# A change to a kernel

A Trainium2 kernel in Tile. Each change is traced through the code before it is run; then its result is given, and at the end why.

## The inputs

From the reference program:

~~~python
D_MODEL = 1024
BATCH = 1
SEQ = 512
DEPTH = 2
MLA_HEADS = 8
MLA_NOPE = 64
MLA_ROPE = 32
MLA_V = 64
MLA_Q_RANK = 768
MLA_KV_RANK = 256
DSA_HEADS = 4
DSA_DIM = 64
IDX_HEADS = 8
IDX_DIM = 32
DSA_TOPK_MAX = 256
RET_HEADS = 4
RET_DK = 64
RET_DV = 64
RET_CHUNK = 128
D_FF = 4 * D_MODEL
ROPE_THETA = 10000.0
EPS = 1e-6
Q_BLOCK = 128
MIX_WIDTH = MLA_HEADS * MLA_V + DSA_HEADS * DSA_DIM + RET_HEADS * RET_DV
MLA_COLS = (MLA_Q_RANK, MLA_KV_RANK, MLA_ROPE)
DSA_COLS = (DSA_HEADS * DSA_DIM, DSA_DIM, DSA_DIM, IDX_HEADS * IDX_DIM, IDX_DIM, IDX_HEADS)
RET_COLS = (RET_HEADS * RET_DK, RET_HEADS * RET_DK, RET_HEADS * RET_DV, RET_HEADS * RET_DV)
SPLITS = MLA_COLS + DSA_COLS + RET_COLS
IN_WIDTH = sum(SPLITS)
kernel_name = 'hymba_mla_dsa_retention_block'
_drawn_inputs = setup_inputs
def setup_inputs(seed: int = 0) -> dict:
    key = jax.random.key(seed)
    ks = jax.random.split(key, 16)
    def nrm(k, shape, scale):
        return jax.random.normal(k, shape, jnp.float32) * scale
    def gain(k, shape):
        return 1.0 + 0.05 * jax.random.normal(k, shape, jnp.float32)
    return {
        'x': nrm(ks[0], (BATCH, SEQ, D_MODEL), 1.0),
        'g_mix': gain(ks[1], (DEPTH, D_MODEL)),
        'w_in': nrm(ks[2], (DEPTH, D_MODEL, IN_WIDTH), D_MODEL ** -0.5),
        'g_q': gain(ks[3], (DEPTH, MLA_Q_RANK)),
        'w_uq': nrm(ks[4], (DEPTH, MLA_Q_RANK, MLA_HEADS * (MLA_NOPE + MLA_ROPE)), MLA_Q_RANK ** -0.5),
        'g_kv': gain(ks[5], (DEPTH, MLA_KV_RANK)),
        'w_ukv': nrm(ks[6], (DEPTH, MLA_KV_RANK, MLA_HEADS * (MLA_NOPE + MLA_V)), MLA_KV_RANK ** -0.5),
        'g_ret': gain(ks[7], (DEPTH, RET_HEADS * RET_DV)),
        'w_out': nrm(ks[8], (DEPTH, MIX_WIDTH, D_MODEL), MIX_WIDTH ** -0.5),
        'g_mlp': gain(ks[9], (DEPTH, D_MODEL)),
        'w_ff1': nrm(ks[10], (DEPTH, D_MODEL, D_FF), D_MODEL ** -0.5),
        'w_ff2': nrm(ks[11], (DEPTH, D_FF, D_MODEL), D_FF ** -0.5),
        'g_final': gain(ks[12], (D_MODEL,)),
    }
def setup_inputs(seed=0):
    import zlib
    import numpy as np
    out = dict(_drawn_inputs(seed))
    spreads = {}
    factors = {'g_q': 8.0, 'g_kv': 3.972, 'g_ret': 2.814}
    for name, (base, spread) in spreads.items():
        noise = np.random.default_rng([zlib.crc32(name.encode()), seed]).standard_normal(out[name].shape)
        drawn = base * np.exp(spread * noise) if base else spread * noise
        out[name] = __import__('jax').numpy.asarray(drawn.astype(out[name].dtype))
    for name, factor in factors.items():
        out[name] = (out[name] * factor).astype(out[name].dtype)
    return out
~~~

## The kernel

This version passes the check below. Parts that the changes do not touch are left out, as marked.

~~~python
from collections import deque
from contextlib import nullcontext
import numpy as np
import concourse.bass as bass
import concourse.tile as tile
from concourse import mybir
from concourse._compat import with_exitstack
F32 = mybir.dt.float32
FR = mybir.dt.float32r
BF = mybir.dt.bfloat16
AF = mybir.ActivationFunctionType
ALU = mybir.AluOpType
AX = mybir.AxisListType
P = 128
T = 512
NB = 4
DEPTH = 2
KD = 8
KP = 16
EPS = 1e-6
LAG = 4
GB = 13
TABB = 2
PB = 6
WB = 4
WRB = 4
OPT_O = 2
WARM = 14
E_ADD = 'v'
RD = 'dd'
NFULL = 6
NPE1 = 3
NPE2 = 7
NEMIT = 4
H0 = 'ap'
L0 = 'v'
W2K = 2
SQ = 'aavaavaa'
OPT_X = 0
OPT_T = 0
E_SS = 'p'
E_ROT = 'pv'
E_RCP = "v"
E_MSK = 'p'
OPT_D = 1
OPT_S = 0
OPT_R = 0
MHI = 'aaap'
MLO = 'vp'
ORDER = 'qi0 rg0 qi1 tk ix1 ix2 F rq0 ix3 rk0 rq1 r1 t2 r1 r1 t3 rk1 t4 rg1 aq1 r1 r1 aq0 F t2 t2 F F F F F t2 F F kv0 kv1 F F t1 F F r2 cq0 t2 t2 r1 r1 cq1 r4 kvf kvc t2 cq2 cq3 t5 r7 cq4 t1 t4 r16 t4 t2 cq5 r12 F F r6 r12 t1 F r2 v0 r16 r14 F r14 r9 cqf r2 t4 mk F t2 r1 r2 cqc r2 r2 r3 F t1 r11 rr0 t1 t4 t4 q0 r4 k1 t5 F k0 t2 r4 F t2 r2 q1 t4 r6 t4 r2 F t10 t10 t3 t4 m0 r2 r6 t2 r5 m1 r3 r2 r1 t3 t2 t5 a0 a1 t2 k2 t4 t4 dm t7 t4 r10 r1 t9 rr1 r1 t7 t3 r2 t4 a2 q2 a3 q3 t3 r3 m2 r7 t6 r10 r2 d2 t5 d3 d0 t15 d1 k3 t4 t2 r2 t2 t1 t3 m3 v1 a4 t8 t1 a6 F t3 r2 t4 t59 t2 r1 t6 r2 a7 r2 t3 t1 t3 a5 t2 t3 F r1 F r3 r2 r10 F r2 F'
PRI = {'fin': 0, 'w': 99, 'e': 59, 't': -225, 'rope': 0, 'split': 133, 'q': -16, 'qm': 0, 'rr': 0, 'v': 5, 'k': 0, 'att': 0, 'pv': 0, 'done': -70, 'ret': -44, 'st': 65, 'x': 0, 'tab': -20, 'cq': 0, 'tok': 15, 'idx': 0, 'dm': 8, 'rg': 0, 'km': 0, 'qi': 0, 'aq': 0}
TOPK = 128
NEG = -1e30
GONE = -3e38
IDX_SCALE = (8 ** -0.5) * (32 ** -0.5)
A_SCALE = 96 ** -0.5
B_SCALE = 64 ** -0.5
G_MIX, G_MLP, G_Q, G_KV, G_RET, G_LAYER = 0, 8, 16, 22, 24, 26
G_FIN = DEPTH * G_LAYER
T_64, T_32, T_M, T_RQ, T_RK = 0, 1, 2, 3, 5
@with_exitstack
def trunk_kernel(ctx, tc, xT, gains, win, wtk, wuq, wukv, wout, wff1, wff2, tabs, cf, cb, outT):
    nc = tc.nc
    PS = bass.MemoryType.PSUM
    one = ctx.enter_context(tc.tile_pool(name="one", bufs=1))
    sb = ctx.enter_context(tc.tile_pool(name="sb", bufs=1))
    pp = ctx.enter_context(tc.tile_pool(name="pp", bufs=1, space=PS))
    dp = ctx.enter_context(tc.tile_pool(name="dp", bufs=1, space=bass.MemoryType.DRAM))
    xd = [dp.tile([P, T], F32, name=f"xd{k}") for k in range(KD)]
    count = {"n": 0, "w": 0}
    def hp(k):
        return tc.high_priority(PRI[k]) if PRI[k] else nullcontext()
    def nm(s):
        count["n"] += 1
        return f"{s}_{count['n']}"
    def S(tag, bufs, shape=None, dt=F32):
        return sb.tile(shape or [P, T], dt, tag=tag, bufs=bufs, name=nm(tag))
    def g_(dt=F32, shape=None):
        return S("g", GB, shape, dt)
    spare = []
    def pair(tag, bufs, dt=FR):
        t = S(tag, bufs, [P, 2, T], dt)
        return t[:, 0], t[:, 1]
    def x_():
        if not spare:
            spare.extend(pair("x", 4, F32))
        return spare.pop(0)
    def x2():
        return pair("x", 4)
    def u2():
        return pair("u", 8)
    def qk_():
        return S("qk", 8, [P, 2, T], FR)
    def p_():
        return S("p", PB, [P, 2, T], FR)
    def v_(shape, dt=FR):
        return S("v", 2, shape, dt)
    weights_spare = []
    def pf_():
        if not weights_spare:
            t = S("p", PB, [P, 2, T])
            weights_spare.extend((t[:, 0], t[:, 1]))
        return weights_spare.pop(0)
    def tiny(w, tag="tiny", bufs=8, dt=F32):
        return sb.tile([P, w], dt, tag=tag, bufs=bufs, name=nm(tag))
    def mm_ps():
        return pp.tile([P, T], F32, tag="mm", bufs=3, name=nm("mm"))
    def sc_ps():
        return pp.tile([P, T], F32, tag="sc", bufs=3, name=nm("sc"))
    def o_ps():
        return pp.tile([P, T], F32, tag="o", bufs=2, name=nm("o"))
    def R(ap):
        return ap.bitcast(F32)
    def tt(eng, op, out, a, b):
        (nc.vector if eng == "v" else nc.gpsimd).tensor_tensor(out, a, b, op=op)
    def mm(out, lhsT, rhs, start, stop):
        return nc.tensor.matmul(out, lhsT, rhs, start=start, stop=stop)
    def mm3(out, ah, al, bh, bl, start, stop):
        mm(out, ah, bh, start, False)
        mm(out, ah, bl, False, False)
        return mm(out, al, bh, False, stop)
# ... lines 122 to 125 left out
        ps = sc_ps()
        nc.tensor.matmul(ps, warm[:, :P], warm, start=True, stop=True)
    gn = one.tile([P, G_FIN + 8], F32, name="gn")
# ... lines 129 to 138 left out
    cft = one.tile([P, 512], F32, name="cft")
    nc.sync.dma_start(cft, cf)
    ident, m01, blk = cft[:, 0:128], cft[:, 128:384], cft[:, 384:512]
    cbt = one.tile([P, 512], BF, name="cbt")
# ... lines 143 to 146 left out
    ones = one.tile([P, 1], F32, name="ones")
    nc.gpsimd.memset(ones, 1.0)
    epst = one.tile([P, 1], F32, name="epst")
    nc.gpsimd.memset(epst, EPS)
    def gcol(i):
        return gn[:, i : i + 1]
    mode = {"hi": "a", "lo": "v"}
    def copy_fr(out, src, eng):
        if eng == "a":
            return nc.scalar.activation(out, src, AF.Copy)
        if eng == "p":
            return nc.gpsimd.tensor_scalar(out, src, 1.0, 1.0, op0=ALU.mult, op1=ALU.mult)
        return nc.vector.tensor_copy(out, src)
    def wchunk(src, width, parts=2):
        with hp("w"):
            raw = S("wr", WRB, [P, 1024])[:, :width]
            nc.sync.dma_start(raw, src)
            return wsplit(raw, width, parts)
    def wsplit(raw, width, parts):
        res = []
        w = width // parts
        for c in range(parts):
            hi, lo = S("wh", WB, None, FR)[:, :w], S("wl", WB, None, FR)[:, :w]
            rc = raw[:, c * w : (c + 1) * w]
            n = count["w"]
# ... lines 172 to 181 left out
    def product(ch, kk, acts, cols=slice(0, T), out=None):
        out = mm_ps() if out is None else out
        per = len(kk) // len(ch)
        for j, k in enumerate(kk):
            ah, al = acts[k]
            h, l = ch[j // per]
            js = slice(j % per * P, j % per * P + P)
            order[j] = mm3(out[:, cols], h[:, js], l[:, js], ah[:, cols], al[:, cols], j == 0, j == len(kk) - 1)
        return out
    def gemm(wsrc, kk, acts, raw=None):
        parts = 2 if len(kk) > 2 else 1
        ch = wchunk(wsrc, len(kk) * P, parts) if raw is None else wsplit(raw, len(kk) * P, parts)
        return product(ch, kk, acts)
    def split(src, hi, lo, eng="a"):
        copy_fr(hi, src, eng)
        nc.vector.tensor_sub(lo, src, R(hi))
    def newton(y, v):
        a = tiny(y.shape[1])
        nc.vector.tensor_mul(a, y, y)
        nc.vector.scalar_tensor_tensor(a, a, -0.5, v, op0=ALU.mult, op1=ALU.mult)
        nc.vector.scalar_tensor_tensor(y, a, 1.5, y, op0=ALU.add, op1=ALU.mult)
    def rstd(ps, dim, r2=None):
        w = ps.shape[1]
        v, y = tiny(w), tiny(w)
        if r2 is None:
            nc.scalar.activation(y, ps, AF.Ln, scale=1.0 / dim, bias=epst)
            nc.vector.tensor_scalar(v, ps, 1.0 / dim, EPS, op0=ALU.mult, op1=ALU.add)
        else:
            nc.vector.scalar_tensor_tensor(v, ps, 1.0 / dim, r2, op0=ALU.mult, op1=ALU.mult)
            nc.scalar.activation(y, v, AF.Ln, bias=epst)
            nc.vector.tensor_scalar(v, v, EPS, None, op0=ALU.add)
        nc.scalar.activation(y, y, AF.Exp, scale=-0.5)
        newton(y, v)
        return y
    def stats(ss, dim, r2=None):
        with hp("st"):
            ps = sc_ps()
            for b in range(NB):
                mm(ps[:, b : b + 1], ss[:, b * P : (b + 1) * P], ones, True, True)
            return rstd(ps[:, :4], dim, r2)
    def bcast(y, out):
        with hp("st"):
            ps = sc_ps()
            for b in range(NB):
                nc.tensor.transpose(ps[:, b * P : (b + 1) * P], y[:, b : b + 1].to_broadcast([P, P]), ident)
            nc.scalar.activation(out, ps, AF.Copy)
    def sumsq_add(ss, src, first, last=False):
        if first:
            nc.scalar.activation(ss, src, AF.Square)
        else:
            s = g_()
            nc.scalar.activation(s, src, AF.Square)
            tt("v" if OPT_S and last else E_SS, ALU.add, ss, ss, s)
    order = {}
    def after(key):
        return tc.issue_after(order[key].ins) if key in order else nullcontext()
    def make_u(xk, gc):
        uh, ul = u2()
        order["uh"] = nc.scalar.activation(uh, xk, AF.Copy, scale=gc)
        order["ul"] = nc.vector.scalar_tensor_tensor(ul, xk, gc, R(uh), op0=ALU.mult, op1=ALU.subtract)
        return uh, ul
    def table(i):
        with hp("tab"):
            t = S("tab", TABB, [P, 2, T])
            with after("aug") if OPT_T else nullcontext():
                nc.sync.dma_start(t, tabs[i])
            return t[:, 0], t[:, 1]
    def zz_():
        return S("p", PB, [P, 2, T], F32)
    def rope(zz, tab, swaps):
        with hp("rope"):
            z, zs = zz[:, 0], zz[:, 1]
            ct, st = tab
            for dst, src in swaps:
                nc.sync.dma_start(zs[dst], z[src])
            tt(E_ROT[0], ALU.mult, z, z, ct)
            tt(E_ROT[1], ALU.mult, zs, zs, st)
            tt(E_ADD, ALU.add, z, z, zs)
            return z
# ... lines 261 to 269 left out
    def push(f):
        pend.append(f)
        while len(pend) > LAG:
            pend.popleft()()
    def flush():
        while pend:
            pend.popleft()()
    def pv_step(key, i, terms, done):
        with hp("pv"):
            q0 = P * min(i, 2)
            if len(terms) == 1:
                if i == 0:
                    pvs[key] = o_ps()
                o = pvs[key]
                nc.tensor.matmul(o[:, q0:], *terms[0], start=i == 0, stop=i == NB - 1, skip_group_check=True)
                if i == NB - 1:
                    done(o)
                return
# ... lines 288 to 290 left out
            for n, (v, p) in enumerate(terms):
                mm(o[:, q0:], v, p, i + n == 0, False)
            if i == NB - 1:
                mm(o, *tail, False, True)
                done(o)
    def recip(y, s):
        nc.scalar.activation(y, s, AF.Ln)
        nc.scalar.activation(y, y, AF.Exp, scale=-1.0)
        tt(E_RCP, ALU.mult, s, s, y)
    ws = [[dp.tile([P, 2, 2, T], F32, name=f"ws{l}_{j}") for j in range(KP // 2)] for l in range(DEPTH)]
    early, late = slice(256, 512), slice(0, 256)
    def half_squares(xv, n, cols):
        t = [g_(F32, [P, 2, 256]) for _ in range(2)]
        for i in range(2):
            nc.scalar.activation(t[i], xv[2 * n + i][:, :, cols], AF.Square)
        nc.vector.tensor_add(t[0], t[0], t[1])
        return t[0]
    def half_stats(sums):
        with hp("st"):
            ps = sc_ps()
            for n, s in enumerate(sums):
                for m in range(2):
                    for b in range(2):
                        nc.tensor.matmul(ps[:, b : b + 1], s[:, m, b * P : (b + 1) * P], ones,
                                         start=n + m + b == 0, stop=n + m == 2, skip_group_check=True)
            return rstd(ps[:, :2], 1024)
    def half_bcast(y, ps):
        for b in range(2):
            nc.tensor.transpose(ps[:, b * P : (b + 1) * P], y[:, b : b + 1].to_broadcast([P, P]), ident)
    class NextLayer:
        def __init__(self, g0):
            self.g0 = g0
            self.u = self.rtok = self.rb = None
        def tile(self, xv, q, m, cols):
            if self.u is None:
                self.u = [u2() for _ in range(KD)]
                self.rtok, self.rb = tiny(4, "rtok", 2), g_()
            k = 2 * q + m
            uh, ul = self.u[k]
            gc = gcol(self.g0 + G_MIX + k)
            src = xv[q][:, m, cols]
            nc.scalar.activation(uh[:, cols], src, AF.Copy, scale=gc)
            nc.vector.scalar_tensor_tensor(ul[:, cols], src, gc, R(uh[:, cols]), op0=ALU.mult, op1=ALU.subtract)
        def finish(self, xv, cols, sums):
            y = half_stats(sums)
            b0 = cols.start // P
            nc.vector.tensor_copy(self.rtok[:, b0 : b0 + 2], y)
            with hp("st"):
                ps = sc_ps()[:, :256]
                half_bcast(y, ps)
                nc.scalar.activation(self.rb[:, cols], ps, AF.Copy)
    class Output:
        def tile(self, xv, q, m, cols):
            pass
        def finish(self, xv, cols, sums):
            y = half_stats(sums)
            rb = sc_ps()[:, :256]
            half_bcast(y, rb)
            for q in range(4):
                t = g_(F32, [P, 2, 256])
                for m in range(2):
                    nc.vector.scalar_tensor_tensor(t[:, m], xv[q][:, m, cols], gcol(G_FIN + 2 * q + m), rb,
                                                   op0=ALU.mult, op1=ALU.mult)
                    (nc.sync if m == 0 else nc.scalar).dma_start(outT[2 * q + m][:, cols], t[:, m])
    def mlp(l, xv, u, rb, nxt):
        act = []
        def up(f):
            if f % 2 == 0:
                tag = (("qk", 8), ("p", PB), ("tab", TABB))[0 if f < 16 else 1 if f < 28 else 2]
                act.append(S(*tag, [P, 2, T]))
            ps = gemm(wff1[l, f], k8, u)
            r = g_()
            nc.vector.scalar_tensor_tensor(r, ps, 0.0, rb, op0=ALU.max, op1=ALU.mult)
            nc.scalar.activation(act[f // 2][:, f % 2], r, AF.Square)
        def prep_first(i):
            with hp("w"):
# ... lines 367 to 369 left out
                a, b = ([w[:, :T], w[:, T:]] for w in t)
                d, sm = g_(), S("sm", 1, [P, 2, T])
                nc.vector.tensor_sub(d, a[0], b[1])
                for h, w in enumerate((a, b)):
                    nc.vector.tensor_add(sm[:, h], w[0], w[1])
                nc.sync.dma_start(ws[l][i // 2][:, :, i % 2], sm)
                nc.vector.tensor_add(t[0], t[0], t[1])
                w = v_([P, 2, 3, T])
                nc.scalar.activation(w[:, 0, 1:], t[0].rearrange("p (h n) -> p h n", h=2), AF.Copy)
                nc.vector.tensor_sub(w[:, 1, 1:], t[0].rearrange("p (h n) -> p h n", h=2), R(w[:, 0, 1:]))
# ... lines 380 to 387 left out
            nc.vector.tensor_sub(c[:, 1, :256], c[:, 0, :256], c[:, 1, :256])
            h1, h2, l2 = g_(FR, two), g_(FR, two), g_(FR, two)
            nc.scalar.activation(h1[:, 0], f1[:, 0], AF.Copy)
            nc.vector.tensor_sub(h1[:, 1], f1[:, 0], R(h1[:, 0]))
# ... lines 392 to 395 left out
        held = {}
        stock, turn = [], [0]
        def slot():
            n = turn[0] % 32
            turn[0] += 1
            if n in (28, 29, 30, 31):
                return g_(FR)
            if n % 20 < 8:
                return S("wh" if n % 2 == 0 else "wl", WB, None, FR)
            if not stock:
                t = v_([P, 6, T])
                stock.extend(t[:, j] for j in range(6))
            return stock.pop(0)
        def split_act(i, cols):
            h, o = (slot().rearrange("p (m n) -> p m n", m=2) for _ in range(2))
            c = act[i][:, :, cols]
            nc.scalar.activation(h, c, AF.Copy)
            nc.vector.tensor_sub(o, c, R(h))
            held[i] = h, o
        def operand(i, e):
            return tuple(t[:, e] for t in held[i])
        def weights(j, what, alloc):
            t = S("wr", WRB, [P, 2, T])
            with hp("w"):
                if what in ("a11", "a22"):
                    s = what == "a22"
                    nc.sync.dma_start(t, wff2[l, 2 * j : 2 * j + 2, s][:, :, T * s : T * s + T].rearrange("k p n -> p k n"))
                else:
                    nc.sync.dma_start(t, ws[l][j][:, what == "s2"])
                wh, wl = alloc(), alloc()
                nc.scalar.activation(wh, t, AF.Copy)
                nc.vector.tensor_sub(wl, t, R(wh))
            return [(wh[:, e], wl[:, e]) for e in range(2)]
        def in_u():
            return S("u", 8, [P, 2, T], FR)
        def in_qk():
            return S("qk", 8, [P, 2, T], FR)
        def mul(outs, w, f, i, ms=range(4)):
            (wh, wl), (fh, fl) = w, f
            for m in ms:
                for n, (a, b) in enumerate(((wh, fh), (wh, fl), (wl, fh))):
                    nc.tensor.matmul(outs[m][0], a[:, m * P : m * P + P], b, start=i == 0 and outs[m][1] and n == 0,
                                     stop=i == KP - 1 and n == 2, skip_group_check=True)
        def both(outs, j, what, alloc, e):
            w = weights(j, what, alloc)
            for n in range(2):
                mul(outs, w[n], operand(2 * j + n, e), 2 * j + n)
        def packed(banks):
            return [(banks[m // 2][:, m % 2 * 256 : m % 2 * 256 + 256], m % 2 == 0) for m in range(4)]
        def evac(banks, *targets):
            with hp("e"):
                for q in range(2):
                    for blk, cols, sign in targets:
                        o = xv[2 * q + blk][:, :, cols]
                        b = banks[q].rearrange("p (m n) -> p m n", m=2)
                        (nc.vector.tensor_add if sign > 0 else nc.vector.tensor_sub)(o, o, b)
        first = {}
        forms = {}
        def mul_first(i):
            for b, (wh, wl, fh, fl) in zip("167", forms.pop(i)):
                mul(packed(first[b]), (wh, wl), (fh, fl), i)
        for f in range(4 * KD):
            up(f)
            if f % 2:
                i = f // 2
                forms[i] = prep_first(i)
                if i == 0:
                    first.update({"1": [sc_ps(), sc_ps()], "6": [sc_ps(), o_ps()], "7": [o_ps(), mm_ps()]})
                elif i < KP - 1:
                    mul_first(i - 1)
# ... lines 466 to 469 left out
        mul_first(KP - 2)
        homes = [S("sm", 1, [P, 2, T], FR), S("wr", WRB, [P, 2, T], FR)]
        both(o3, 0, "a11", lambda: homes.pop(0), 0)
        mul_first(KP - 1)
# ... lines 474 to 511 left out
        for j in range(4, 8):
            w4[j] = weights(j, "a22", in_qk)
            if j == 5:
                for q in range(4):
                    for m in range(2):
                        nxt.tile(xv, q, m, early)
# ... lines 518 to 522 left out
        for m in range(4):
# ... lines 524 to 529 left out
            for blk in range(2):
                nxt.tile(xv, m // 2 * 2 + blk, m % 2, late)
# ... lines 532 to 535 left out
    for l in range(DEPTH):
        G0 = l * G_LAYER
        mode.update(hi=MHI, lo=MLO)
        begun, ready = {}, {}
        if l == 0:
# ... lines 541 to 550 left out
            for k in range(KD):
                h, w = ch[k // 4]
                js = slice(k % 4 * P, k % 4 * P + P)
                mm3(out, h[:, js], w[:, js], *u[k], k == 0, k == KD - 1)
                for b in range(NB):
                    nc.tensor.matmul(sums[:, b : b + 1], squares[k][:, b * P : (b + 1) * P], ones,
                                     start=k + b == 0, stop=k == KD - 1, skip_group_check=True)
# ... lines 558 to 560 left out
            with hp("st"), after("wh"), after("wl"):
                y = rstd(sums[:, :NB], 1024)
            nc.vector.tensor_copy(rtok, y)
            rb = g_()
# ... lines 565 to 571 left out
        def win_tile(n):
            if l == 0 and n in begun:
                return begun[n]
            if n in begun:
                ch, out = begun[n]
                return product(ch, k8, u, late, out)
            if n in ready:
                return product(ready[n], k8, u)
            return gemm(win[l, n], k8, u)
        def scaled(ps, z):
            with hp("e"):
                nc.vector.tensor_mul(z[:, 0] if len(z.shape) == 3 else z, ps, rb)
            return z
        z = rope(scaled(win_tile(0), zz_()), table(T_M), mixed)
        kmh, kml, kmd = S("km", 3, None, FR), S("km", 3, None, FR), S("km", 3, None, FR)
        split(z, kmh, kml)
        nc.sync.dma_start(R(kmd[0:64]), R(kmh[0:64]))
        nc.sync.dma_start(R(kmd[64:128]), R(kml[0:64]))
        kst = g_(FR, [96, T])
        nc.sync.dma_start(R(kst[0:32]), R(kmh[96:128]))
        nc.sync.dma_start(R(kst[32:64]), R(kmh[96:128]))
        nc.sync.dma_start(R(kst[64:96]), R(kml[96:128]))
        nc.gpsimd.memset(R(kmh[96:97]), -1.0)
        tab = table(T_32)
        qst = {}
        def qi_tile(t):
            z = rope(scaled(win_tile(1 + t), zz_()), tab, half)
            qh, ql = g_(FR), g_(FR)
            split(z, qh, ql)
            if not qst:
                qst["s"] = v_([96, 2, 4, 384])
            s = qst["s"][:, t]
            nc.sync.dma_start(R(s[0:32]), R(qh[:, P:]))
            nc.sync.dma_start(R(s[32:64]), R(ql[:, P:]))
            nc.sync.dma_start(R(s[64:96]), R(qh[:, P:]))
            qst[t] = s
        vt = []
        wtoks = []
        def token_tiles():
            vall = v_([P, 4 * T])
            vd = S("vd", 1, [P, NB, P])
            vr = vall.rearrange("p (b h s d) -> p b h s d", b=NB, h=4, s=2)
            vt.extend((vd, None, vall.rearrange("p (b h d) -> p b h d", b=NB, h=4)))
            nc.gpsimd.memset(vd[:, :, 0:64], 1.0)
            wtok = tiny(32, "wtok", 1)
            wtoks.append(wtok)
            tps = [mm_ps(), mm_ps(), o_ps(), o_ps()]
            for c in range(3):
                nk = min(3, KD - 3 * c)
                for j, (h_, l_) in enumerate(wchunk(wtk[l, c][:, : nk * 328], nk * 328, nk)):
                    k = 3 * c + j
                    ah, al = u[k]
                    for b in range(NB):
                        bs = slice(b * P, (b + 1) * P)
                        mm3(tps[b][:, :328], ah[:, bs], al[:, bs], h_, l_, k == 0, k == KD - 1)
            for b in range(NB):
                o = tps[b]
                z = g_()
# ... lines 630 to 638 left out
                split(zv, vr[:, b, :, 0], vr[:, b, :, 1])
        mix = [(None, None)] * 8
        fill_top, fill_ret = deque(), deque()
        maskadd = [cq256, None, None, None]
        accs = [None] * NB
        def index_scores(j):
            n = P * (j + 1)
# ... lines 646 to 658 left out
        def top_round(j):
            with hp("t"):
                m8 = tiny(8, "m8", 6)
                nc.vector.max(m8, accs[j])
                nc.vector.match_replace(out=accs[j], in_to_replace=m8, in_values=accs[j], imm_value=GONE)
        def top_mask(j):
            ma = S(f"ma{j}", 1, [P, P * (j + 1)], BF)
            nc.vector.tensor_scalar(ma, accs[j], -2e38, NEG, op0=ALU.is_gt, op1=ALU.mult)
            maskadd[j] = ma
        for _ in range(TOPK // 8):
            for j in range(1, NB):
                fill_top.append((top_round, j))
        for j in range(1, NB):
            fill_top.append((top_mask, j))
        def filler(n_top, n_ret):
            for q, n in ((fill_top, n_top), (fill_ret, n_ret)):
                for _ in range(n):
                    if q:
                        f, *a = q.popleft()
                        f(*a)
# ... lines 679 to 681 left out
        def rq_tile(pr, base, tb):
            z = rope(scaled(win_tile(base + pr), zz_()), table(tb + pr), odd)
            a = qk_()
            lows = (x_() if base == 3 else g_()).bitcast(FR)
            if RD[base == 3] == "d":
                hi = g_(FR)
                split(z, hi, lows)
                for e in range(2):
# ... lines 690 to 702 left out
        def ret_score(pr, e, i):
            (rq, rql), (rk, _) = rqk[3, pr], rqk[5, pr]
            rows = slice(64 * e, 64 * e + 64)
            q0 = P * min(i, 2)
            n = T - q0
            ps = sc_ps()[:, :n]
            ks = slice(i * P, (i + 1) * P)
            mm(ps, rk[:, e, ks], rq[:, e, q0:], True, False)
            mm(ps, rk[rows, e, ks], rql[rows, q0:], False, True)
            pt = p_()[:, :, :n]
            ph, pl = pt[:, 0], pt[:, 1]
# ... lines 714 to 719 left out
        def ret_done(pr, e, o):
            with hp("ret"):
# ... lines 722 to 745 left out
                split(rt, mh, ml)
                mix[6 + pr] = (mh, ml)
        dq = {}
        def aq_tile(t):
            with hp("aq"):
                a = (qk_(), qk_())
                dq[t] = a
                nc.gpsimd.memset(R(a[1][64:96]), 0.0)
                z = rope(scaled(win_tile(9 + t), zz_()), table(T_64), half)
                qh, ql = g_(FR), g_(FR)
                split(z, qh, ql)
                nc.sync.dma_start(R(a[0][0:64]), R(qh))
                nc.sync.dma_start(R(a[0][64:128]), R(qh))
                nc.sync.dma_start(R(a[1][0:64]), R(ql))
# ... lines 760 to 771 left out
                sgs[pr] = sg
        class LowRank:
            def __init__(self, n0, cnt, gc, dim):
                self.n0, self.cnt, self.gc, self.dim = n0, cnt, gc, dim
                self.raws = {}
                self.s2 = None
            def tile(self, t):
                if t == 0:
                    self.s2 = S("ss", 1)
                ps = win_tile(self.n0 + t)
                z = x_()
                nc.scalar.activation(z, ps, AF.Copy)
                sumsq_add(self.s2, z, t == 0, t == self.cnt - 1)
                self.raws[t] = z
            def direct(self, t, alloc):
                if t == 0:
                    self.s2 = S("ss", 1)
                ps = win_tile(self.n0 + t)
                h_, l_ = alloc()
                gc = gcol(self.gc + t)
                with hp("cq"):
                    nc.scalar.activation(h_, ps, AF.Copy, scale=gc)
                    nc.vector.scalar_tensor_tensor(l_, ps, gc, R(h_), op0=ALU.mult, op1=ALU.subtract)
                sumsq_add(self.s2, ps, t == 0, t == self.cnt - 1)
                return h_, l_
            def factor(self):
                r2 = tiny(4)
                nc.vector.tensor_mul(r2, rtok, rtok)
                y = stats(self.s2, self.dim, r2)
                f = tiny(4)
                nc.vector.tensor_mul(f, y, rtok)
                self.fb = g_()
                bcast(f, self.fb)
            def convert(self, alloc):
                res = []
                for t in range(self.cnt):
                    z = self.raws[t]
                    nc.vector.scalar_tensor_tensor(z, z, gcol(self.gc + t), self.fb, op0=ALU.mult, op1=ALU.mult)
                    h_, l_ = alloc(FR), alloc(FR)
                    split(z, h_, l_, "a")
                    res.append((h_, l_))
                return res
        for pr in range(2):
            for e in range(2):
                for i in range(NB):
                    fill_ret.append((ret_score, pr, e, i))
        kv = LowRank(11, 2, G0 + G_KV, 256)
        cq = LowRank(13, 6, G0 + G_Q, 768)
        kvn, uq = [], []
        aug = [96, 32]
        rrow = [slice(64, 96), slice(0, 32)]
        krows = [slice(0, 97), slice(0, 128)]
        prow = [slice(0, 96), slice(0, 128)]
        mk = []
        mq = {}
        def mla_keys():
            mk.extend((qk_(), qk_()) for _ in range(2))
            for e in range(2):
                if e:
                    nc.gpsimd.memset(R(mk[e][0][32:64]), 0.0)
                    nc.gpsimd.memset(R(mk[e][1][32:64]), 0.0)
                nc.gpsimd.memset(R(mk[e][0][aug[e] : aug[e] + 1]), -1.0)
                for i, km in enumerate((kmh, kml)):
                    for pr in range(2):
                        nc.sync.dma_start(R(mk[e][i][rrow[e], pr]), R(km[64:96]))
        vv = {}
        wk = {}
        def round_v(rd):
            with hp("v"):
                v = v_([P, NB, 2, 192], F32)
                for pr in range(2):
                    nc.gpsimd.memset(v[:, :, pr, 64:128], 1.0)
                vv[rd] = v
                ((wkh, wkl),) = wchunk(wukv[l, rd][:, 512:], 512, 1)
                for b in range(NB):
                    ps = mm_ps()[:, :256]
                    for k in range(2):
                        ah, al = kvn[k]
                        vs = slice(k * 256, 256 + k * 256)
                        mm3(ps, ah[:, b * P : (b + 1) * P], al[:, b * P : (b + 1) * P], wkh[:, vs], wkl[:, vs],
                            k == 0, k == 1)
                    dst = v[:, b].rearrange("p r (e d) -> p r e d", e=3)[:, :, 0:3:2]
                    nc.scalar.activation(dst, ps.rearrange("p (r e d) -> p r e d", r=2, e=2), AF.Copy)
        def round_rope(rd):
            with hp("rr"):
                zz = zz_()
                ps = gemm(wuq[l, 4 + rd], range(6), uq)
                nc.vector.tensor_mul(zz[:, 0], ps, cq.fb)
                z = rope(zz, table(T_32), half)
                rh, rl = g_(FR), g_(FR)
                split(z, rh, rl)
                wk[rd] = (rh, rl)
        def pair_k(gp):
            with hp("k"):
                rd, pr = divmod(gp, 2)
                psk = gemm(wukv[l, rd][:, pr * 256 : pr * 256 + 256], range(2), kvn)
                for e in range(2):
                    rows = slice(64 * e, 64 * e + 64)
                    split(psk[rows], mk[e][0][rows, pr], mk[e][1][rows, pr])
        def pair_q(gp):
            with hp("q"):
                rd, pr = divmod(gp, 2)
                ps = gemm(wuq[l, gp], range(6), uq)
                psq = g_()
                with hp("e"):
                    nc.vector.tensor_mul(psq, ps, cq.fb)
                for e in range(2):
                    mq[gp, e] = q = u2()
                    for i in range(2):
                        if e:
                            nc.gpsimd.memset(R(q[i][32:64]), 0.0)
                        nc.sync.dma_start(R(q[i][rrow[e]]), R(wk[rd][i][2 * pr + e : 128 : 4]))
                for e in range(2):
                    rows = slice(64 * e, 64 * e + 64)
                    q = mq[gp, e]
                    split(psq[rows], q[0][rows], q[1][rows])
        def pair_max(gp):
            with hp("qm"):
                rd, pr = divmod(gp, 2)
                mtp = tiny(8)
                for e in range(2):
                    q = mq[gp, e]
                    kr = prow[e]
                    ps = sc_ps()
                    for j in range(2):
                        o = ps[:, 256 * j : 256 * j + 256]
                        mm(o, q[0][kr, j * P : (j + 1) * P], mk[e][0][kr, pr, :256], True, False)
                        if j == 0:
                            mm(o, idb, cq256, False, True)
                        else:
                            mm(o[:, P:], idb, cq256[:, :P], False, True)
                    nc.vector.tensor_reduce(mtp[:, 4 * e : 4 * e + 2],
                                            ps.rearrange("p (j k) -> p j k", j=2), axis=AX.X, op=ALU.max)
                    for j in (2, 3):
                        n = P * (j + 1)
                        ps = sc_ps()[:, :n]
                        mm(ps, q[0][kr, j * P : (j + 1) * P], mk[e][0][kr, pr, :n], True, False)
                        mm(ps[:, j * P :], idb, cq256[:, :P], False, True)
                        nc.vector.tensor_reduce(mtp[:, 4 * e + j : 4 * e + j + 1], ps, axis=AX.X, op=ALU.max)
                ps = sc_ps()
                nc.tensor.transpose(ps[0:8, 0:P], mtp, ident)
                mr = sb.tile([16, P], FR, tag="mr", bufs=2, name=nm("mr"))
                nc.scalar.activation(mr[0:8], ps[0:8, 0:P], AF.Copy)
                for e in range(2):
                    order["aug"] = nc.sync.dma_start(R(mq[gp, e][0][aug[e] : aug[e] + 1]), R(mr[4 * e : 4 * e + 4]))
        oss = {}
        def pair_done(gp, e, o):
            with hp("done"):
                rows = slice(64 * e, 64 * e + 64)
                if e == 0:
                    oss[gp] = g_()
                    if OPT_O:
                        oss[gp, "v"] = g_()
                s = oss[gp]
                nc.scalar.activation(s[rows], o[64 - 64 * e : 128 - 64 * e], AF.Copy)
                if OPT_O:
                    nc.scalar.activation(oss[gp, "v"][rows], o[rows], AF.Copy)
                else:
                    oss[gp, e] = o
                if e == 0:
                    return
                y = g_()
                recip(y, s)
                if OPT_O:
                    (nc.gpsimd if OPT_O == 1 else nc.vector).tensor_mul(y, oss[gp, "v"], y)
                else:
                    for e in range(2):
                        rows = slice(64 * e, 64 * e + 64)
                        nc.vector.tensor_mul(y[rows], oss[gp, e][rows], y[rows])
                nc.vector.scalar_tensor_tensor(s, s, 2.0, y, op0=ALU.subtract, op1=ALU.mult)
                mt_ = qk_()
                mh, ml = mt_[:, 0], mt_[:, 1]
                nc.scalar.activation(mh, s, AF.Copy, scale=-1.0)
                nc.vector.scalar_tensor_tensor(ml, s, -1.0, R(mh), op0=ALU.mult, op1=ALU.subtract)
                mix[gp] = (mh, ml)
        def pair_attn(gp, heads=(0, 1)):
            rd, pr = divmod(gp, 2)
            v = vv[rd]
            for e in heads:
                qh, ql = mq[gp, e]
                kh, kl = mk[e][0][:, pr], mk[e][1][:, pr]
                kr, k1 = krows[e], prow[e]
                cs = slice(64 * e, 64 * e + 128)
                for i in range(NB):
                    q0 = P * min(i, 2)
                    n = T - q0
                    ks = slice(i * P, (i + 1) * P)
                    ps = sc_ps()[:, :n]
                    mm(ps, kh[kr, ks], qh[kr, q0:], True, False)
                    mm(ps, kh[k1, ks], ql[k1, q0:], False, False)
                    if i < 3:
                        mm(ps[:, :P], idb, ck256[:, P:], False, False)
                    else:
                        mm(ps, idb, ck256, False, False)
                    mm(ps, kl[k1, ks], qh[k1, q0:], False, True)
                    p = pf_()[:, :n]
                    nc.scalar.activation(p, ps, AF.Exp, scale=A_SCALE)
                    terms = [(v[:, i, pr, cs], p)]
                    push(lambda i=i, terms=terms, e=e: pv_step("a", i, terms, lambda o: pair_done(gp, e, o)))
        def dsa_max():
            with hp("dm"):
                mt = tiny(16, "mt", 2)
                mtv = mt.rearrange("p (h j) -> p j h", j=NB)
                for j in range(NB):
                    n = max(2, j + 1) * P
                    per = T // n
                    for h0 in range(0, 4, per):
                        ps = sc_ps()
                        for h in range(h0, h0 + per):
                            o = ps[:, (h - h0) * n : (h - h0 + 1) * n]
                            mm(o, dq[h // 2][0][0:64, h % 2, j * P : (j + 1) * P], kmh[0:64, :n], True, False)
                            mm(o, idb, maskadd[j][:, :n], False, True)
                        nc.vector.tensor_reduce(mtv[:, j, h0 : h0 + per],
                                                ps[:, : per * n].rearrange("p (h k) -> p h k", h=per),
                                                axis=AX.X, op=ALU.max)
                ps = sc_ps()
                nc.tensor.transpose(ps[0:16, 0:P], mt, ident)
                mr = sb.tile([16, P], FR, tag="mr", bufs=2, name=nm("mr"))
                nc.scalar.activation(mr, ps[0:16, 0:P], AF.Copy)
                for t in range(2):
                    nc.sync.dma_start(R(dq[t][1][96:97]), R(mr[8 * t : 8 * t + 8]))
        dsa_o = [None]
        def dsa_pv(j, i, p):
            with hp("pv"):
                if i == 0:
                    dsa_o[0] = o_ps()
                o = dsa_o[0]
                mm(o, vt[0][:, i], p, i == 0, i == j)
                if i < j:
                    return
                js = slice(j * P, (j + 1) * P)
                hs = slice(64, 128)
                s, y, oh = g_(), g_(), g_()
                nc.scalar.activation(s[hs], o[0:64], AF.Copy)
                if OPT_D:
                    nc.scalar.activation(oh[hs], o[hs], AF.Copy)
                recip(y[hs], s[hs])
                nc.vector.tensor_mul(y[hs], (oh if OPT_D else o)[hs], y[hs])
                nc.vector.scalar_tensor_tensor(s[hs], s[hs], 2.0, y[hs], op0=ALU.subtract, op1=ALU.mult)
                oh = oh.bitcast(FR)
                nc.scalar.activation(oh[hs], s[hs], AF.Copy, scale=-1.0)
                s4 = s[hs].rearrange("p (t e n) -> p t e n", t=2, e=2)
                h4 = oh[hs].rearrange("p (t e n) -> p t e n", t=2, e=2)
                for h in range(4):
                    rows = slice(64 * (h % 2), 64 * (h % 2) + 64)
                    nc.scalar.activation(mix[4 + h // 2][0][rows, js], s4[:, h // 2, h % 2], AF.Copy, scale=-1.0)
                    nc.vector.scalar_tensor_tensor(mix[4 + h // 2][1][rows, js], s4[:, h // 2, h % 2], -1.0,
                                                   R(h4[:, h // 2, h % 2]), op0=ALU.mult, op1=ALU.subtract)
        def dsa_score(j, i):
            js = slice(j * P, (j + 1) * P)
            ps = sc_ps()
            ks = slice(i * P, (i + 1) * P)
            for t in range(2):
                pt = ps[:, t * 256 : t * 256 + 256]
                mm(pt, kmd[:, ks], dq[t][0][:, :, js], True, False)
                mm(pt, maskadd[j][:, ks], id2, False, False)
                mm(pt, kmh[0:97, ks], dq[t][1][0:97, :, js], False, True)
            p = pf_()
            nc.scalar.activation(p, ps, AF.Exp, scale=B_SCALE)
            push(lambda: dsa_pv(j, i, p))
        def dsa_block(j):
            if mix[4][0] is None:
                for t in (4, 5):
                    mix[t] = (g_(FR), g_(FR))
            for i in range(j + 1):
                dsa_score(j, i)
        for step in ORDER.split():
            name, num = step.rstrip("0123456789"), step[len(step.rstrip("0123456789")) :]
            n = int(num or 0)
            if name == "qi":
                qi_tile(n)
            elif name == "tk":
                token_tiles()
            elif name == "ix":
                index_scores(n)
            elif name == "rq":
                rq_tile(n, 3, T_RQ)
            elif name == "rk":
                rq_tile(n, 5, T_RK)
            elif name == "rg":
                rg_tile(n)
            elif name == "aq":
                aq_tile(n)
            elif name == "kv":
                kv.tile(n)
            elif name == "kvf":
                kv.factor()
            elif name == "kvc":
                kvn.extend(kv.convert(g_))
            elif name == "cq":
                uq.append(cq.direct(n, x2 if n < 4 else u2))
            elif name == "cqf":
                cq.factor()
            elif name == "cqc":
                pass
            elif name == "mk":
                mla_keys()
            elif name == "v":
                round_v(n)
            elif name == "rr":
                round_rope(n)
            elif name == "k":
                pair_k(n)
            elif name == "q":
                pair_q(n)
            elif name == "m":
                pair_max(n)
            elif name == "a":
                pair_attn(n // 2, (n % 2,))
            elif name == "dm":
                dsa_max()
            elif name == "d":
                dsa_block(n)
            elif name == "t":
                filler(n, 0)
            elif name == "r":
                filler(0, n)
            elif name == "F":
                flush()
            else:
                raise KeyError(step)
        ss = S("ss", 1)
        xp = [S("x", 4, [P, 2, T]) for _ in range(4)]
        x = [xp[n // 2][:, n % 2] for n in range(KD)]
        for n in range(KD):
            with after("aug") if OPT_X else nullcontext():
                nc.sync.dma_start(x[n], xsrc[n])
        for n in range(KD):
            ps = gemm(wout[l, n], (6, 7, 4, 5, 0, 1, 2, 3), mix)
            nc.vector.tensor_add(x[n], x[n], ps)
            sumsq_add(ss, x[n], n == 0, n == KD - 1)
        mode.update(hi="a", lo="v")
        u = [make_u(x[k], gcol(G0 + G_MLP + k)) for k in range(KD)]
        y = stats(ss, 1024)
        rb = g_()
        bcast(y, rb)
        nxt = NextLayer(G0 + G_LAYER) if l + 1 < DEPTH else Output()
        sums = mlp(l, xp, u, rb, nxt)
        if l + 1 < DEPTH:
            for n in range(KD):
                nc.sync.dma_start(xd[n], x[n])
        xsrc = xd
    nxt.finish(xp, late, sums)
def _constants():
    import ml_dtypes
    def cs(d):
        inv = (10000.0 ** (-np.arange(0, d, 2) / d)).astype(np.float32)
        ang = (np.arange(T, dtype=np.float32)[:, None] * inv[None, :]).astype(np.float64)
        return np.cos(ang).T, np.sin(ang).T
    def block(d, h):
        c, s = (np.repeat(t, h, 0) for t in cs(d))
        return np.concatenate([c, c]), np.concatenate([-s, s])
    def pairs(d):
        c, s = (np.repeat(t, 2, 0) for t in cs(d))
        s = s.copy()
        s[0::2] *= -1
        return c, s
    lg = np.log1p(-np.exp2(-5.0 - np.arange(4, dtype=np.float32)), dtype=np.float32).astype(np.float64)
    pos = np.arange(T, dtype=np.float64)
    tabs = [*block(64, 2), *block(32, 4)]
    for one, two in zip(block(64, 1), block(32, 1)):
        tabs.append(np.concatenate([one, two, two]))
    c64, s64 = pairs(64)
    for sign, scale in ((1.0, 1.0), (-1.0, 64.0 ** -0.5)):
        for pr in range(2):
            dec = [np.exp(sign * pos * lg[2 * pr + e]) * scale for e in range(2)]
            tabs.append(np.concatenate([c64 * dec[0], c64 * dec[1]]))
            tabs.append(np.concatenate([s64 * dec[0], s64 * dec[1]]))
    tabs = np.stack(tabs).astype(np.float32).reshape(-1, 2, P, T).transpose(0, 2, 1, 3)
    i = np.arange(P)
    ident = np.eye(P)
    cmq = np.where(i[None, :] <= i[:, None], 0.0, NEG)
    c01 = (i[:, None] <= i[None, :]).astype(np.float64)
    m01 = np.concatenate([np.zeros((P, P)), c01], 1)
    blk = np.kron(np.eye(2), np.full((64, 64), 1.0 / 64))
    cf = np.concatenate([ident, m01, blk], 1).astype(np.float32)
    ckk = np.where(i[:, None] <= i[None, :], 0.0, NEG)
    full = np.full((P, P), NEG)
    cb = np.concatenate([ident, cmq, full, ckk], 1).astype(ml_dtypes.bfloat16)
    return tabs, cf, cb
def _pack(w):
    K, N = w.shape
    return w.reshape(K // P, P, N // P, P).transpose(2, 1, 0, 3).reshape(N // P, P, K)
def _heads(cols, d, h):
    return cols.reshape(-1, h, 2, d // 2).transpose(0, 2, 3, 1).reshape(-1)
def _interleave(cols, d):
    return cols.reshape(-1, 2, d // 2).transpose(0, 2, 1).reshape(-1)
def _layout(inputs):
    f = {k: np.ascontiguousarray(np.asarray(v)) for k, v in inputs.items()}
    o = np.cumsum([0, 768, 256, 32, 256, 64, 64, 256, 32, 8, 256, 256, 256, 256])
    cq, ckv, kr, aq, ak, av, qi, ki, wi, rq, rk, rv, rg = [np.arange(o[i], o[i + 1]) for i in range(13)]
    perm = np.concatenate([ak, kr, ki, _heads(qi, 32, 4), _interleave(rq, 64), _interleave(rk, 64), rg,
                           _heads(aq, 64, 2), ckv, cq])
    tperm = np.concatenate([av, rv, wi])
    uqc = np.arange(768).reshape(8, 96)
    uqperm = np.concatenate([uqc[:, :64].reshape(-1), _heads(uqc[:, 64:].reshape(-1), 32, 4)])
    ukc = np.arange(1024).reshape(8, 128)
    kcols, vcols = ukc[:, :64].reshape(-1), ukc[:, 64:].reshape(-1)
    d = {}
    d["xT"] = np.ascontiguousarray(f["x"][0].T).reshape(KD, P, T)
    gs = []
    for l in range(DEPTH):
        for n in ("g_mix", "g_mlp", "g_q", "g_kv", "g_ret"):
            gs.append(f[n][l].reshape(-1, P).T)
    gs.append(f["g_final"].reshape(-1, P).T)
    d["gains"] = np.concatenate(gs, 1)
    L = range(DEPTH)
    d["win"] = np.stack([_pack(f["w_in"][l][:, perm]) for l in L])
    wtk = np.zeros((DEPTH, 9, P, 328), np.float32)
    for l in L:
        wtk[l, :8] = f["w_in"][l][:, tperm].reshape(KD, P, 328)
    d["wtk"] = wtk.reshape(DEPTH, 3, 3, P, 328).transpose(0, 1, 3, 2, 4).reshape(DEPTH, 3, P, 984)
    d["wuq"] = np.stack([_pack(f["w_uq"][l][:, uqperm]) for l in L])
    wk = np.stack([_pack(f["w_ukv"][l][:, kcols]) for l in L]).reshape(DEPTH, 2, 2, P, 256)
    wk = wk.transpose(0, 1, 3, 2, 4).reshape(DEPTH, 2, P, 512)
    wv = np.stack([f["w_ukv"][l][:, vcols].reshape(2, P, 2, 256).transpose(2, 1, 0, 3).reshape(2, P, 512)
                   for l in L])
    d["wukv"] = np.concatenate([wk, wv], 3)
    mo = np.concatenate([np.arange(t * P, (t + 1) * P) for t in (6, 7, 4, 5, 0, 1, 2, 3)])
    d["wout"] = np.stack([_pack(f["w_out"][l][mo]) for l in L])
    d["wff1"] = np.stack([_pack(f["w_ff1"][l]) for l in L])
    rows = np.concatenate([np.arange(t * P, (t + 1) * P) for t in (0, 1, 4, 5, 2, 3, 6, 7)])
    w2 = np.stack([f["w_ff2"][l][:, rows] for l in L]).reshape(DEPTH, KP, 2, P, 2, T)
    d["wff2"] = w2.transpose(0, 1, 4, 3, 2, 5).reshape(DEPTH, KP, 2, P, 2 * T)
    d["tabs"], d["cf"], d["cb"] = _constants()
    return {k: np.ascontiguousarray(v) for k, v in d.items()}
def kernel(**inputs):
    import concourse.bacc as _bacc
    from concourse.bass_utils import run_bass_kernel_spmd as _run
    d = _layout(inputs)
    nc = _bacc.Bacc("TRN2", target_bir_lowering=False, num_devices=1, dynamic_dma_scratch_size=1024)
    args = {k: nc.dram_tensor("in_" + k, v.shape, mybir.dt.from_np(v.dtype), kind="ExternalInput").ap()
            for k, v in d.items()}
    args["outT"] = nc.dram_tensor("out_t", (KD, P, T), F32, kind="ExternalOutput").ap()
    with tile.TileContext(nc) as tc:
        trunk_kernel(tc, **args)
    r = _run(nc, [{"in_" + k: v for k, v in d.items()}], core_ids=[0])
    return np.ascontiguousarray(r.results[0]["out_t"].reshape(KD * P, T).T).reshape(1, T, KD * P)
~~~

## The check

Each version is built for the chip and then run in the instruction-level simulator with its race detector on. The run must end, and the outputs must be finite and agree with the reference within bounds. A version can fail by a data race, a semaphore race, a deadlock, NaN or inf, wrong values, a read of memory that it has not written, or a refusal by the build. The simulator fills memory that was never written with NaN and refuses most reads of bytes that still belong to an earlier tile. Tile gives a tile its slot at its first write; tiles of one tag take their slots in the order in which the code first writes them, while other ready work may be reordered; a deadlock over slots is found when the kernel is built.

## Change 1, to the kernel above

~~~diff
--- before.py
+++ after.py
@@ -47,7 +47,7 @@
 OPT_R = 0
 MHI = 'aaap'
 MLO = 'vp'
-ORDER = 'qi0 rg0 qi1 tk ix1 ix2 F rq0 ix3 rk0 rq1 r1 t2 r1 r1 t3 rk1 t4 rg1 aq1 r1 r1 aq0 F t2 t2 F F F F F t2 F F kv0 kv1 F F t1 F F r2 cq0 t2 t2 r1 r1 cq1 r4 kvf kvc t2 cq2 cq3 t5 r7 cq4 t1 t4 r16 t4 t2 cq5 r12 F F r6 r12 t1 F r2 v0 r16 r14 F r14 r9 cqf r2 t4 mk F t2 r1 r2 cqc r2 r2 r3 F t1 r11 rr0 t1 t4 t4 q0 r4 k1 t5 F k0 t2 r4 F t2 r2 q1 t4 r6 t4 r2 F t10 t10 t3 t4 m0 r2 r6 t2 r5 m1 r3 r2 r1 t3 t2 t5 a0 a1 t2 k2 t4 t4 dm t7 t4 r10 r1 t9 rr1 r1 t7 t3 r2 t4 a2 q2 a3 q3 t3 r3 m2 r7 t6 r10 r2 d2 t5 d3 d0 t15 d1 k3 t4 t2 r2 t2 t1 t3 m3 v1 a4 t8 t1 a6 F t3 r2 t4 t59 t2 r1 t6 r2 a7 r2 t3 t1 t3 a5 t2 t3 F r1 F r3 r2 r10 F r2 F'
+ORDER = 'qi0 rg0 qi1 tk ix1 ix2 F rq0 ix3 rk0 rq1 r1 r1 r1 rk1 rg1 t1 r1 r1 F kv0 kv1 t1 r2 cq0 t1 r1 r1 cq1 t1 r4 kvf kvc t1 cq2 t1 aq1 aq0 cq3 t1 r7 cq4 t1 cq5 t1 F cqf mk t1 v0 t2 rr0 t1 k0 t1 q0 t1 k1 t1 q1 t1 m0 t1 m1 t2 a0 t2 a1 t2 k2 t2 rr1 t2 q2 t2 a2 t2 a3 t2 m2 t2 k3 t2 q3 t2 v1 t2 m3 t2 a4 t3 a5 t59 dm a6 a7 d3 d2 d1 d0 F'
 PRI = {'fin': 0, 'w': 99, 'e': 59, 't': -225, 'rope': 0, 'split': 133, 'q': -16, 'qm': 0, 'rr': 0, 'v': 5, 'k': 0, 'att': 0, 'pv': 0, 'done': -70, 'ret': -44, 'st': 65, 'x': 0, 'tab': -20, 'cq': 0, 'tok': 15, 'idx': 0, 'dm': 8, 'rg': 0, 'km': 0, 'qi': 0, 'aq': 0}
 TOPK = 128
 NEG = -1e30
@@ -838,7 +838,10 @@
         wk = {}
         def round_v(rd):
             with hp("v"):
-                v = v_([P, NB, 2, 192], F32)
+                if not vv:
+                    t = v_([P, 2, NB, 2, 192], F32)
+                    vv.update({"all": t})
+                v = vv["all"][:, rd]
                 for pr in range(2):
                     nc.gpsimd.memset(v[:, :, pr, 64:128], 1.0)
                 vv[rd] = v
@@ -939,7 +942,9 @@
                         rows = slice(64 * e, 64 * e + 64)
                         nc.vector.tensor_mul(y[rows], oss[gp, e][rows], y[rows])
                 nc.vector.scalar_tensor_tensor(s, s, 2.0, y, op0=ALU.subtract, op1=ALU.mult)
-                mt_ = qk_()
+                if gp == 0:
+                    oss["mix"] = v_([P, 3, 2, T])
+                mt_ = oss["mix"][:, gp] if gp < 3 else S("sm", 1, [P, 2, T], FR)
                 mh, ml = mt_[:, 0], mt_[:, 1]
                 nc.scalar.activation(mh, s, AF.Copy, scale=-1.0)
                 nc.vector.scalar_tensor_tensor(ml, s, -1.0, R(mh), op0=ALU.mult, op1=ALU.subtract)
@@ -1097,7 +1102,7 @@
             with after("aug") if OPT_X else nullcontext():
                 nc.sync.dma_start(x[n], xsrc[n])
         for n in range(KD):
-            ps = gemm(wout[l, n], (6, 7, 4, 5, 0, 1, 2, 3), mix)
+            ps = gemm(wout[l, n], (6, 7, 0, 1, 2, 3, 4, 5), mix)
             nc.vector.tensor_add(x[n], x[n], ps)
             sumsq_add(ss, x[n], n == 0, n == KD - 1)
         mode.update(hi="a", lo="v")
@@ -1187,7 +1192,7 @@
     wv = np.stack([f["w_ukv"][l][:, vcols].reshape(2, P, 2, 256).transpose(2, 1, 0, 3).reshape(2, P, 512)
                    for l in L])
     d["wukv"] = np.concatenate([wk, wv], 3)
-    mo = np.concatenate([np.arange(t * P, (t + 1) * P) for t in (6, 7, 4, 5, 0, 1, 2, 3)])
+    mo = np.concatenate([np.arange(t * P, (t + 1) * P) for t in (6, 7, 0, 1, 2, 3, 4, 5)])
     d["wout"] = np.stack([_pack(f["w_out"][l][mo]) for l in L])
     d["wff1"] = np.stack([_pack(f["w_ff1"][l]) for l in L])
     rows = np.concatenate([np.arange(t * P, (t + 1) * P) for t in (0, 1, 4, 5, 2, 3, 6, 7)])
~~~

### Trace

1. The diff, hunk by hunk.
   - `ORDER`: moves `aq1 aq0` behind `cq2`, thins the `t` and `r` fillers, and groups `k q m a`. It puts `t59 dm` before `a6 a7` and all `d` blocks last (3, 2, 1, 0). This touches tags g, p, x, u, qk, v, mm, sc and o.
   - `round_v`: one v tile `[P, 2, NB, 2, 192]` for both rounds, indexed by `rd`.
   - `pair_done`: results of gp 0 to 2 go to a v tile `[P, 3, 2, T]`, and gp 3 goes to tag `sm` (1 buffer). Both replace `qk_()`.
   - `gemm(wout...)`: K order becomes 6, 7, 0, 1, 2, 3, 4, 5.
   - `_layout`: `mo` gets the same order.

2. Names and numbers in `ORDER`. The prefix up to `rk0 rq1` is unchanged, so the first window tiles (0, 1, 7, 2) meet `begun` and `ready` as before. The later producers are all present: `rk1 rg1`, `kv0 kv1`, `cq0` to `cq5` in rising order, `kvf` before `kvc`, and `cqf` after `cq5`. Each of `k`, `q`, `m` appears once for 0 to 3, `a` for 0 to 7, and `d` for 0 to 3. `cqc` was `pass`, so its absence removes nothing.

3. Does `fill_ret` empty before its results are read? It holds 2·2·4 = 16 items. The new counts are 3, 5, 7, 9, 13, and `r7` takes the last three. Item 8 (first of pair 1) runs in the `r2` to `cq1` stretch, after `rq1` and `rk1`. The `F` before `cqf` flushes the four pending steps, so `ret_done(1,1)` precedes every attention step.

4. Does `fill_top` empty before `dm`? It holds 48 + 3 = 51 items, and `t59` alone exceeds that. The first `t1` follows `ix3`, so `accs[1..3]` should exist (`index_scores` is partly left out but unchanged). `maskadd` is complete before `dsa_max` and the `d` blocks read it.

5. Do pairs overwrite keys still in use? `pair_k(2)` writes `mk[e][i][rows, 0]`, which a0 and a1 read; `k2` comes after `a1`. The deferred part is only `pv_step`, which reads v and p, not mk. `k3` writes index 1 after `a2 a3`. `m2` follows `k2 q2`, and `m3` follows `k3 q3`. `m3` and `v1` precede `a4`. `rr1` precedes `q2`, and `wk[0]` was last read by `q1`. Keys, row 96 and row 32 are all written before their first matmul.

6. Tag v, 2 slots, in order of first write: `qst`, `vall`, the combined v, the mix tile.
   - The combined tile needs `qst` released, which follows `ix3`.
   - The mix tile needs `vall` released; its readers are the retention pv steps, all emitted before `cqf`.
   - Round 1 lives inside the third tile, so no fifth tile is asked for before the MLP.
   - Had `v1` stayed a separate tile, it would have stood behind the mix tile in first-write order and waited for round 0's v tile to be released. The merge removes that.
   - The MLP's `v_` tiles come after `wout` in program order. `wout` needs wr, wh, wl, mm, x, ss and g but no v slot, so both slots come free.

7. Sizes. The combined v is 2·4·2·192 = 3072 elements, 12288 bytes. The mix is 3·2·512 = 3072. The existing `[P, 6, T]` is also 3072, so the slot does not grow. `sm` keeps `[P, 2, T]`.

8. Shapes and types. `vv["all"][:, rd]` is `[P, 4, 2, 192]`. The memset slice, `v[:, b].rearrange(..., e=3)` and `v[:, i, pr, cs]` all fit. `if not vv` is true only at `v0`, because `vv = {}` is made per layer; `"all"` does not collide with 0 or 1. `oss["mix"][:, gp]` is `[P, 2, T]`, FR by default, written by ACT and DVE as before. At gp 3 the `sm` tile is also FR. `oss["mix"]` is set at gp 0, before gp 1 and 2, because pending steps pop in order.

9. Tag `sm`, one slot. Its printed users are the MLP's `sm` and `homes`. For layer 1 the previous MLP has finished with it by its own order. The MLP of the same layer writes `sm` first in `prep_first(0)`, after the `wout` products that read `mix[3]`. Where `ret_done` keeps `mix[6+pr]` is left out, so its tag is not visible.

10. Tag qk, 8 slots: `rq0 rk0 rq1 rk1` (4), dq (4), mk (4). dq fits beside the first four. mk waits for the retention scores, which are complete. dq now lives to the last `d` and mk to `a7`, which is exactly 8. Would the old `qk_()` in `pair_done` cycle here? It would have needed a ninth slot, but the hunk takes it out of this tag.

11. Tag x, 4 slots: the rq lows pair, the kv pair, `cq0`, `cq1`. `cq2` takes the kv pair's slot after `kvc`. `cq3` waits for the last retention score in `r7`. That score needs sc and p, not x or mm. Meanwhile `cq3`, `cq4` and `cq5` hold at most three mm banks, and there are three. `aq`, which also uses mm, now stands before `cq3`, so it adds no fourth holder.

12. Tag u, 8 slots. `cq4` waits for the layer's u, whose last reader is the `cq5` product. All other window tiles, `aq` included, precede it. Afterwards, of the printed users: cq4 and cq5 (2), q0 (2), q1 (2), q2 (2) = 8. `q3` can reuse slots released by a2 and a3, which precede it.

13. Tag g, 13 slots. `rb` now lives past `kvc`, to `aq0`: rb 1, kvn 4, kv.fb 1, aq's 2, plus any gate tiles from the partly hidden `rg_tile`. That leaves room. During attention: kvn 4, cq.fb 1, wk 2, psq 1, oss and y 3 = 11. If the scores in `accs` sit here too, their release waits on `top_round` and `top_mask`, which need no g slot, so later filler can still run. In the `d` blocks kvn is gone: mix 4 plus s, y, oh 3.

14. Tag p, 6 slots. At `aq`, four pending retention tiles plus one `zz` each time stay within six. At `rr1`, four pending halves are two or three slots. `pf_` calls total 32 + 10, so pairs close evenly.

15. DSA. `d3` first: `dsa_block` sets `mix[4]` and `mix[5]` once, and each block fills its own 128 columns. The last `F` flushes `d0` before `wout`. Row 96 of `dq[t][1]` is written by `dm` before `d3`; rows 64 to 95 are zeroed in `aq_tile`. The pending a7 steps pop during `d3`, so `mix[3]` is set.

16. `wout`: the position j in the packed weights follows `mo`, and `acts[k]` follows the same tuple, so each row block meets its own activation. Only the fp32 sum order changes.

17. Weighing. No printed line gives a wrong operand, an unwritten read or a slot cycle. The riskiest new access is the mix tile in tag v at gp 0, needing `vall` released; it is closed by the `F` before `cqf` after sixteen retention steps. What remains open is the tag used inside `ret_done` and the fine g balance. The forecast is a pass.

Verdict before the run: it passes the check (chance of passing: 85 in 100).

### Result

The version passed the check.

## Why change 1 passed

A near version deadlocked:

~~~text
DeadlockException: Deadlock detected!
Tile vd_1379_7080 (needed by I-7081, InstMemset from kernel.py::615) is waiting for a slot of tag 'vd' of pool 'sb' (bufs=1); all of that tag's slots are held by vd_85_443.
Tile tab_486_2122 (needed by I-2123, InstDMACopy from kernel.py::247) is waiting for a slot of tag 'tab' of pool 'sb' (bufs=2); all of that tag's slots are held by tab_385_1710, tab_439_1937.
Tile u_288_1300 (needed by I-1301, InstActivation from kernel.py::156) is waiting for a slot of tag 'u' of pool 'sb' (bufs=8); all of that tag's slots are held by u_21_146, u_23_151, u_25_156, u_27_161, u_29_166, u_31_171, u_33_176, u_35_181.
[cut]
~~~

From that version to this one:

~~~diff
--- before.py
+++ after.py
@@ -48,5 +48,5 @@
 MHI = 'aaap'
 MLO = 'vp'
-ORDER = 'qi0 rg0 qi1 tk ix1 ix2 F rq0 ix3 rk0 rq1 r1 r1 r1 rk1 rg1 t1 r1 r1 F kv0 kv1 t1 r2 cq0 t1 r1 r1 cq1 t1 r4 kvf kvc t1 cq2 t1 cq3 t1 r7 cq4 t1 cq5 t1 F cqf mk t1 v0 t2 rr0 t1 k0 t1 q0 t1 k1 t1 q1 t1 m0 t2 aq1 t1 m1 t2 a0 t2 a1 t2 k2 t2 rr1 t2 q2 t2 a2 t2 aq0 t2 a3 t2 m2 t2 k3 t2 q3 t2 v1 t2 m3 t2 a4 t3 a5 t59 dm a6 a7 d3 d2 d1 d0 F'
+ORDER = 'qi0 rg0 qi1 tk ix1 ix2 F rq0 ix3 rk0 rq1 r1 r1 r1 rk1 rg1 t1 r1 r1 F kv0 kv1 t1 r2 cq0 t1 r1 r1 cq1 t1 r4 kvf kvc t1 cq2 t1 aq1 aq0 cq3 t1 r7 cq4 t1 cq5 t1 F cqf mk t1 v0 t2 rr0 t1 k0 t1 q0 t1 k1 t1 q1 t1 m0 t1 m1 t2 a0 t2 a1 t2 k2 t2 rr1 t2 q2 t2 a2 t2 a3 t2 m2 t2 k3 t2 q3 t2 v1 t2 m3 t2 a4 t3 a5 t59 dm a6 a7 d3 d2 d1 d0 F'
 PRI = {'fin': 0, 'w': 99, 'e': 59, 't': -225, 'rope': 0, 'split': 133, 'q': -16, 'qm': 0, 'rr': 0, 'v': 5, 'k': 0, 'att': 0, 'pv': 0, 'done': -70, 'ret': -44, 'st': 65, 'x': 0, 'tab': -20, 'cq': 0, 'tok': 15, 'idx': 0, 'dm': 8, 'rg': 0, 'km': 0, 'qi': 0, 'aq': 0}
 TOPK = 128
@@ -839,5 +839,8 @@
         def round_v(rd):
             with hp("v"):
-                v = v_([P, NB, 2, 192], F32)
+                if not vv:
+                    t = v_([P, 2, NB, 2, 192], F32)
+                    vv.update({"all": t})
+                v = vv["all"][:, rd]
                 for pr in range(2):
                     nc.gpsimd.memset(v[:, :, pr, 64:128], 1.0)
@@ -940,5 +943,7 @@
                         nc.vector.tensor_mul(y[rows], oss[gp, e][rows], y[rows])
                 nc.vector.scalar_tensor_tensor(s, s, 2.0, y, op0=ALU.subtract, op1=ALU.mult)
-                mt_ = qk_()
+                if gp == 0:
+                    oss["mix"] = v_([P, 3, 2, T])
+                mt_ = oss["mix"][:, gp] if gp < 3 else S("sm", 1, [P, 2, T], FR)
                 mh, ml = mt_[:, 0], mt_[:, 1]
                 nc.scalar.activation(mh, s, AF.Copy, scale=-1.0)
~~~

The weakest place is tag `u`. Layer 0's eight `u` tiles fill its 8 slots, and they free only after the last `win_tile` product. `cq4` and `cq5` need new `u` slots through `cq.direct(n, x2 if n < 4 else u2)`. This version puts `aq1 aq0` before `cq3`, so the `cq5` product is the last reader and nothing older waits on `cq4` or `cq5`.

The near version put `aq1` after `m0` and `aq0` after `a2`. Both call `win_tile(9 + t)`, which reads every `u` tile. Their `mm` banks come after those of `rr0`, `q0` and `q1`, whose `gemm(..., uq)` needs `cq4` and `cq5`. Those wait for `u` slots, so the circle closes. The message shows it: `u_288_1300` waits while `u_21_146` to `u_35_181` hold all 8. `tab_486_2122`, waiting on `tab_385_1710` and `tab_439_1937`, is likely `rr1`'s table behind those of `rr0` and `aq1`: `rr0` needs `cq4` and so never finishes with its table. `vd_1379_7080` is likely layer 1's tile, a consequence.

I-1301 is a plain `copy_fr` activation by its line, not the scaled one in `direct`. The waiting tile is therefore likely a retention result of `ret_done`, whose allocation is left out. The deciding rule, first writes of one tag in code order, comes from the stated check; the held slots come from the message. The two runs also differ in `round_v` and `pair_done`. The old `qk_()` in `pair_done` would ask for a ninth `qk` slot beside `mk` and `dq`, as step 10 says, but the printed part of the message names no `qk` tile.

On a chip. No chip run of this version is shown, and a pass in the simulator leaves that open.

The trace in hindsight. The forecast was right. Step 12 decided it: `cq4` waits for the layer's `u`, and "`aq` included" precedes it. Step 11 adds that `aq` holds no fourth `mm` bank. Step 17 instead ranked the mix tile in tag `v` as riskiest, though the near run stuck on `u`.

The recounts hold: 16 retention items as 3, 5, 7, 9, 13, 16; 48 + 3 = 51 top items; 3072 elements in each large `v` tile; 32 + 10 = 42 `pf_` calls. Step 12's sum of 8 may omit `ret_done`'s results, if they sit in `u`.

Steps 4, 6, 9 and 13 rested partly on left-out lines. The pass settles `ret_done`'s tag and the `g` balance for the build.

To carry over. When a projection step moves in an issue order, find the last reader of its shared input tiles. Check that earlier work in the same PSUM tag that depends on a tile waiting for the slots those inputs hold cannot hold all the tag's banks.
